# A change to a kernel

A Trainium2 kernel in raw Bass. Each change is traced through the code before it is run; then its result is given, and at the end why.

## The inputs

From the reference program:

~~~python
D_MODEL = 1024
BATCH = 1
SEQ = 512
DEPTH = 2
GRID_W = 64
CTX_LEN = 256
HEAD_DIM = 64
ROPE_THETA = 10000.0
Q_BLOCK = 128
EPS = 1e-6
GLA_HEADS = 4
GLA_DK = 32
GLA_DV = 64
GLA_WIDTH = GLA_HEADS * GLA_DV
GLA_GATE_RANK = 16
GLA_GATE_NORM = 16.0
GLA_CHUNK = 64
MLA_HEADS = 6
MLA_NOPE = 64
MLA_ROPE = 32
MLA_V = 64
MLA_Q_LORA = 256
MLA_KV_LORA = 256
MLA_WIDTH = MLA_HEADS * MLA_V
GQA_HEADS = 6
GQA_KV_HEADS = 2
GQA_GROUP = GQA_HEADS // GQA_KV_HEADS
GQA_WIDTH = GQA_HEADS * HEAD_DIM
D_MIX = GLA_WIDTH + MLA_WIDTH + GQA_WIDTH
GLA_COLS = (GLA_HEADS * GLA_DK, GLA_HEADS * GLA_DK, GLA_WIDTH, GLA_WIDTH, 2 * GLA_GATE_RANK)
MLA_COLS = (MLA_Q_LORA, MLA_KV_LORA, MLA_ROPE, MLA_WIDTH)
GQA_COLS = (GQA_HEADS * HEAD_DIM, GQA_KV_HEADS * HEAD_DIM, GQA_KV_HEADS * HEAD_DIM, GQA_WIDTH)
IN_COLS = GLA_COLS + MLA_COLS + GQA_COLS
D_IN = sum(IN_COLS)
kernel_name = 'hybrid_gla_mla_gqa_diffusion_trunk'
_drawn_inputs = setup_inputs
def setup_inputs(seed: int = 0) -> dict:
    key = jax.random.key(seed)
    ks = jax.random.split(key, 24)
    f32 = jnp.float32
    L = DEPTH
    def nrm(k, shape, s):
        return jax.random.normal(k, shape, f32) * s
    def gain(k, shape):
        return 1.0 + 0.02 * jax.random.normal(k, shape, f32)
    return {
        'x': nrm(ks[0], (BATCH, SEQ, D_MODEL), 1.0),
        'c': nrm(ks[1], (BATCH, D_MODEL), 1.0),
        'ctx': nrm(ks[2], (BATCH, CTX_LEN, D_MODEL), 1.0),
        'c_ctx': nrm(ks[3], (D_MODEL,), 1.0),
        'norm_w': gain(ks[4], (L, D_MODEL)),
        'w_mod': nrm(ks[5], (L, D_MODEL, 3 * D_MODEL), D_MODEL ** -0.5),
        'b_mod': nrm(ks[6], (L, 3 * D_MODEL), 0.01),
        'w_in': nrm(ks[7], (L, D_MODEL, D_IN), D_MODEL ** -0.5),
        'gla_w_a_fwd': nrm(ks[8], (L, GLA_GATE_RANK, GLA_HEADS * GLA_DK), GLA_GATE_RANK ** -0.5),
        'gla_b_a_fwd': nrm(ks[9], (L, GLA_HEADS * GLA_DK), 0.1),
        'gla_w_a_bwd': nrm(ks[10], (L, GLA_GATE_RANK, GLA_HEADS * GLA_DK), GLA_GATE_RANK ** -0.5),
        'gla_b_a_bwd': nrm(ks[11], (L, GLA_HEADS * GLA_DK), 0.1),
        'gla_norm_w': gain(ks[12], (L, GLA_DV)),
        'mla_q_norm_w': gain(ks[13], (L, MLA_Q_LORA)),
        'mla_w_uq': nrm(ks[14], (L, MLA_Q_LORA, MLA_HEADS * (MLA_NOPE + MLA_ROPE)), MLA_Q_LORA ** -0.5),
        'mla_kv_norm_w': gain(ks[15], (L, MLA_KV_LORA)),
        'mla_w_ukv': nrm(ks[16], (L, MLA_KV_LORA, MLA_HEADS * (MLA_NOPE + MLA_V)), MLA_KV_LORA ** -0.5),
        'gqa_q_norm_w': gain(ks[17], (L, HEAD_DIM)),
        'gqa_k_norm_w': gain(ks[18], (L, HEAD_DIM)),
        'w_out': nrm(ks[19], (L, D_MIX, D_MODEL), D_MIX ** -0.5),
        'final_norm_w': gain(ks[20], (D_MODEL,)),
    }
def setup_inputs(seed=0):
    import zlib
    import numpy as np
    out = dict(_drawn_inputs(seed))
    spreads = {}
    factors = {'norm_w': 4.242,
     'b_mod': 3.903,
     'gla_b_a_fwd': 3.726,
     'gla_b_a_bwd': 4.498,
     'gla_norm_w': 8.0,
     'mla_q_norm_w': 8.0,
     'mla_kv_norm_w': 8.0,
     'gqa_q_norm_w': 8.0,
     'gqa_k_norm_w': 8.0,
     'final_norm_w': 2.947}
    for name, (base, spread) in spreads.items():
        noise = np.random.default_rng([zlib.crc32(name.encode()), seed]).standard_normal(out[name].shape)
        drawn = base * np.exp(spread * noise) if base else spread * noise
        out[name] = jnp.asarray(drawn.astype(out[name].dtype))
    for name, factor in factors.items():
        out[name] = (out[name] * factor).astype(out[name].dtype)
    return out
~~~

## The kernel

This version passes the check below. Parts that the changes do not touch are left out, as marked.

~~~python
from contextlib import ExitStack
import numpy as np
import concourse.bass as bass
from concourse import mybir
ALU = mybir.AluOpType
ACT = mybir.ActivationFunctionType
F32 = mybir.dt.float32
F32R = mybir.dt.float32r
BF16 = mybir.dt.bfloat16
I32 = mybir.dt.int32
AX = mybir.AxisListType.X
P = 128
DEPTH = 2
D = 1024
KD = D // P
NC_TOK, NL_TOK = 256, 512
T = NC_TOK + NL_TOK
TILES = T // P
CTX, LAT = (0, NC_TOK), (NC_TOK, NL_TOK)
# ... lines 20 to 22 left out
MLA_H, NOPE, ROPE, LORA = 6, 64, 32, 256
# ... lines 24 to 84 left out
class Tally:
    def __init__(self, before=None):
        self.before = before
# ... lines 88 to 90 left out
    def sem(self, stage):
        if stage not in self.sems:
            self.sems[stage] = self.ctx.enter_context(self.nc.semaphore(stage))
            self.count[stage] = 0
        return self.sems[stage]
    def up(self, stage, *step, by=1):
        s = self.sem(stage)
        self.count[stage] += by
        self.mark[(stage, step)] = self.count[stage]
        return s, by
    def dma(self, stage, *step):
        return self.up(stage, *step, by=16)
    def at(self, stage, *step):
        return self.sem(stage), self.before.mark[(stage, step)] if self.before else 1
    def let_go(self, group, stage, *step):
        self.freed.setdefault(group, []).append((stage, step))
    def bank(self, group):
        return self.before.order.index(group) % RING if self.before else 0
def build(nc, tally, a, out):
    up, dma, at, let_go = tally.up, tally.dma, tally.at, tally.let_go
    with ExitStack() as ctx:
        tally.ctx, tally.nc = ctx, nc
        def sb(name, shape, dt=F32):
            return ctx.enter_context(nc.sbuf_tensor(name, shape, dt))
        def twice(name, shape):
            with nc.sbuf_tensor(name + "_parts", shape, F32R) as parts:
                pass
            return sb(name, shape), parts
        banks = [ctx.enter_context(nc.psum_tensor(f"bank{i}", [P, 512], F32)) for i in range(RING)]
        pv_banks = [ctx.enter_context(nc.psum_tensor(f"pv{i}", [P, 512], F32)) for i in range(2)]
        def ps(*group):
            return banks[tally.bank(group)]
# ... lines 123 to 129 stand in the diff
              for o in (3072, 2048)]
        qbd = [hA[:, 4096 + 512 * d:4608 + 512 * d].rearrange("p (h t) -> p h t", h=4) for d in range(2)]
        Sbd = [hA[:, 5120 + 512 * d:5632 + 512 * d].rearrange("p (c h v) -> p c h v", c=2, h=4)
               for d in range(2)]
        W, w_lo = twice("W", [P, 2, KD, 512])
        XA = sb("XA", [P, TILES * D])
        X = XA[:].rearrange("p (t n) -> p t n", t=TILES)
        Ef = [XA[:, d * T:(d + 1) * T] for d in range(2)]
        ki = [XA[:, (2 + d) * T:(3 + d) * T] for d in range(2)]
        qd = [XA[:, (4 + d) * T:(5 + d) * T] for d in range(2)]
        kd = [XA[:, (6 + d) * T:(7 + d) * T] for d in range(2)]
# ... lines 141 to 143 left out
        YA, y_lo = twice("YA", [P, KD * T])
        xn = YA[:].rearrange("p (t n) -> p t n", t=TILES)
        Y = YA[:].rearrange("p (k t) -> p k t", k=KD)
        glaqk, glaqk_parts = twice("glaqk", [P, 2, T])
        small = sb("small", [P, T])
        cqkv = sb("cqkv", [P, 4, T])
        CQ = cqkv[:].rearrange("p f t -> p (f t)")
        gate = CQ[:, 0:2048].rearrange("p (s n) -> p s n", s=2)
        fnw = CQ[:, 2048:3072]
        gqk, gqk_parts = twice("gqk", [P, 4, T])
        glav, glav_parts = twice("glav", [P, TILES, 256])
# ... lines 155 to 160 stand in the diff
        tz = sb("tz", [P, 2, 512])
        rt = sb("rt", [P, 2, 512])
        cumA = sb("cumA", [P, 2 * T])
        cum = [cumA[:, d * T:(d + 1) * T] for d in range(2)]
        brow = cumA[:, 0:1024].rearrange("p (b n) -> p b n", b=2)
        modrow = cumA[:, 1024:1536]
        w_units = W[:].rearrange("p a k n -> p (a k n)").rearrange("p (b s k n) -> p b s k n", b=2, s=4, k=KD)
# ... lines 168 to 174 stand in the diff
        sel = con[:, C_SEL:C_SEL + 256].rearrange("p (s n) -> p s n", s=2)
        mask = [con[:, c:c + P].bitcast(I32) for c in (C_MF, C_MB)]
        headed = con[:, C_BD:C_BD + GLA_H]
        cosg, sing, tabm = (con[:, c:c + 512] for c in (C_COSG, C_SING, C_TABM))
        ones = sb("ones", [P, P])
        keep = sb("keep", [P, T], BF16)
        eps = sb("eps", [P, 1])
        vec = rt[0:V_ROWS, 0, 0:P]
        vt = sb("vt", [P, V_ROWS])
        vth = sb("vth", [P, V_ROWS])
        ct = sb("ct", [P, 2, 16])
        sc = sb("sc", [P, KD, 32])
        modc = sb("modc", [P, 16, 2])
        mA = sb("mA", [P, KD, 2])
        mB = sb("mB", [P, KD, 2])
        ssx = sb("ssx", [P, TILES])
        rx = sb("rx", [P, TILES])
        dec = sb("dec", [P, 2, NCHUNK])
        on = sq[:, 0, :].rearrange("p (b c) -> p b c", b=2)
        sqo = sq[:, 1, 0:256]
        ss4 = sb("ss4", [P, 2, 4])
# ... lines 196 to 201 stand in the diff
        y_hi, y_lo = (e[:].rearrange("p (k t) -> p k t", k=KD) for e in (y_hi, y_lo))
        h_hi = y_hi
        h_lo = [h_low[:, k, :] for k in range(5)] + [rounded[:, k, :] for k in range(2)] + [y_lo[:, KD - 1, :]]
# ... lines 205 to 209 left out
        heads = list(range(MLA_H + GQA_H))
        def qbs(l):
            return ([(0, 256, 256)] if l < DEPTH - 1 else []) + [(256, 512, T)]
# ... lines 213 to 217 left out
        def lat_of(l):
            return slice(NC_TOK, T) if l == DEPTH - 1 else slice(0, T)
# ... lines 220 to 225 left out
        def prob_reader(l, slot):
            per = sum(nk // P for _, _, nk in qbs(l))
# ... lines 228 to 235 left out
        def _(sp):
            def block_dma(i):
# ... lines 238 to 240 left out
                if i in AFTER_IN:
                    sp.wait_ge(*at("filled", "F", AFTER_IN[i], "z7", LAT))
# ... lines 243 to 245 left out
                sp.dma_start(dst, src[:, :, 512 * b:512 * b + 512]).then_inc(*dma(stage, i))
            def unit_dma(l, u):
# ... lines 248 to 254 left out
                for o, c, n in cols:
                    sp.dma_start(w_units[:, 0, slot, :, o:o + n], src[:, :, c:c + n])\
                        .then_inc(*dma(f"w_unit{slot}", l, u))
            def rows(r, n, src):
                sp.dma_start(vec[r:r + n, :], src).then_inc(*dma("vec_in"))
# ... lines 260 to 268 left out
            for r, name in ((V_GN, "gla_norm_w"), (V_QN, "gqa_q_norm_w"), (V_KN, "gqa_k_norm_w")):
                for half in range(2):
                    sp.dma_start(vec[r:r + 2, half * 64:half * 64 + 64], a[name]).then_inc(*dma("vec_in"))
            sp.dma_start(con[:, C_ID:C_ID + P], a["consts"][:, C_ID:C_ID + P]).then_inc(*dma("ident_in"))
            for t in range(TILES):
                src = a["ctx"][0, t * P:(t + 1) * P, :] if t < 2 else a["x"][0, (t - 2) * P:(t - 1) * P, :]
                sp.dma_start(X[:, t, :], src).then_inc(*dma("x_in", 0))
            for i in range(1, 4):
                block_dma(i)
            sp.dma_start(con[:, P:C_END], a["consts"][:, P:C_END]).then_inc(*dma("con_in"))
# ... lines 279 to 284 left out
        def _(pool):
# ... lines 286 to 289 left out
            pool.memset(vg[:, :, :, 64:128], 1.0).then_inc(*up("pool_init"))
            pool.memset(wa[:], 0.0).then_inc(*up("pool_init", "wa"))
            pool.wait_ge(*at("pool_init", "keep1"))
# ... lines 293 to 304 stand in the diff
                    pool.wait_ge(*at("filled", "ga", l - 1, 1, LAT))
                    pool.wait_ge(*at("filled", "sc", l - 1, heads[-1], 256, TILES - 1))
                pool.dma_start(wa[0:RANK, 0, :], a["gla_w_a_fwd"][l]).then_inc(*dma("wa_in", l))
                pool.dma_start(wa[RANK:2 * RANK, 1, :], a["gla_w_a_bwd"][l]).then_inc(*dma("wa_in", l))
# ... lines 309 to 316 stand in the diff
                for h in range(2):
                    w = w_units[:, 0, 0].rearrange("p k (g b s j) -> p k g b s j", g=4, b=2, s=2)
                    pool.tensor_copy(w[:, :, 3, :, 1 - h, :], w[:, :, 2, :, h, :]).then_inc(*up("swap_kr", l))
                pool.wait_ge(*at("wu_in", l))
# ... lines 321 to 323 left out
                pool.wait_ge(*at("filled", "F", l, "z7", LAT))
                pool.memset(hA[:, 2048:4096], 0.0).then_inc(*up("bd_zero", l))
                def head_ones(b):
                    pool.wait_ge(*at("bd_zero", l))
                    pool.memset(kh[b][96:97, :], 1.0).then_inc(*up("kh_ones", l, b))
                    pool.wait_ge(*at("kr_rope", l))
                    pool.wait_ge(*at("kh_ones", l, b))
                    pool.tensor_copy(kh[b][64:96, :], small[64:96, :]).then_inc(*up("kh_rope", l, b))
                head_ones(0)
                round_k(l, 0)
# ... lines 334 to 341 left out
                            .then_inc(*up("Sbd", l, t, d))
                pool.wait_ge(*at("filled", "o", l, TILES - 1))
                pool.wait_ge(*at("round_k", l, 0))
# ... lines 345 to 354 stand in the diff
                    for s in range(2):
                        pool.dma_start(brow[s:s + 1, b, :], a["b_mod"][l:l + 1, 2048 + 512 * b:2560 + 512 * b])\
# ... lines 357 to 363 stand in the diff
                        pool.wait_ge(*at("k_pad", l, 0, 1))
                    pool.memset(k_low[g][64:96, :].bitcast(F32), 0.0).then_inc(*up("k_pad", l, g, 0))
                    pool.memset(k_low[g][96:97, :].bitcast(F32), 1.0).then_inc(*up("k_pad", l, g, 1))
                pool.wait_ge(*at("k_pad", l, 1, 1))
                for b in range(2):
                    pool.wait_ge(*at("filled", "sc", l, MLA_H + b - 2, 256, TILES - 1))
# ... lines 370 to 377 left out
                pool.wait_ge(*at("pv_filled", l, MLA_H - 1, 256))
                if l == 0:
                    for t in range(TILES):
                        src = a["ctx"][0, t * P:(t + 1) * P, :] if t < 2 else a["x"][0, (t - 2) * P:(t - 1) * P, :]
                        pool.dma_start(X[:, t, :], src).then_inc(*dma("x_back", l))
                else:
                    pool.wait_ge(*at("x_saved", l - 1))
                    for t in range(2, TILES):
                        pool.dma_start(X[:, t, :], x_dram[(t - 2) * P:(t - 1) * P, :]).then_inc(*dma("x_back", l))
                if l == DEPTH - 1:
                    pool.dma_start(fnw, a["final_norm_w"].partition_broadcast(P)).then_inc(*dma("fnw_in"))
                if l < DEPTH - 1:
                    layer_weights(l + 1)
                    for t in range(2, TILES):
                        pool.wait_ge(*at("resid", l, t, 1))
                        pool.dma_start(x_dram[(t - 2) * P:(t - 1) * P, :], X[:, t, :]).then_inc(*dma("x_saved", l))
            for t in range(2, TILES):
                pool.wait_ge(*at("final", t))
                pool.dma_start(out[0, (t - 2) * P:(t - 1) * P, :], X[:, t, :]).then_inc(*dma("stored"))
            pool.wait_ge(*at("stored"))
        @block.scalar
        def _(act):
# ... lines 400 to 402 left out
            def mod_rows(l, b):
                if b < 4:
# ... lines 405 to 407 left out
                    act.activation(modrow, ps("mod", l, b)[:], ACT.Copy).then_inc(*up("modrow", l, b))
                    let_go(("mod", l, b), "modrow", l, b)
                else:
                    for s in range(2):
                        act.wait_ge(*at("filled", "gate", l, b - 4, s))
                        act.activation(gate[:, s, 512 * (b - 4):512 * (b - 3)], ps("gate", l, b - 4, s)[:],
                                       ACT.Copy).then_inc(*up("gate_row", l, b - 4, s))
# ... lines 415 to 440 left out
            for l in range(DEPTH):
# ... lines 442 to 448 left out
                def unit_high(u):
# ... lines 450 to 455 left out
                    act.activation(w_unit_parts[:, 1, slot], w_units[:, 0, slot], ACT.Copy).then_inc(*up("w_high", l, u))
# ... lines 457 to 469 left out
                for item in SEQ:
# ... lines 471 to 492 left out
                    elif item == "ga":
                        for d in range(2):
# ... lines 495 to 499 left out
                            act.wait_ge(*at("g_abs", l, d, LAT))
# ... lines 501 to 537 left out
                    elif item == "kdT":
                        for d in range(2):
                            for half in range(2):
                                act.wait_ge(*at("filled", "kdT", l, d, half))
                                act.wait_ge(*at("gla_factors", l, d))
                                act.activation(kdtok[d][:, 3 * half:3 * half + 3, :],
                                               ps("kdT", l, d, half)[:, 0:384].rearrange("p (t c) -> p t c", t=3),
                                               ACT.Copy).then_inc(*up("kdtok", l, d, half))
                                let_go(("kdT", l, d, half), "kdtok", l, d, half)
                act.preload_act_table_set("natural_log_exp_and_others")
                def o_out(t):
# ... lines 549 to 551 left out
                    act.activation(on[:, t % 2, :], ps("o", l, t)[:, 0:256], ACT.Copy).then_inc(*up("o_copy", l, t))
                    let_go(("o", l, t), "o_copy", l, t)
# ... lines 554 to 559 left out
                def head_in(h):
# ... lines 561 to 563 left out
                    for c in chunks_of("q", l):
                        act.wait_ge(*at("filled", "qp", l, h, c))
                        r = 64 if c == LAT else 96
                        act.activation(qh[b][0:r, c[0]:sum(c)], ps("qp", l, h, c)[0:r, 0:c[1]], ACT.Copy)\
# ... lines 568 to 584 stand in the diff
                        act.activation(k_twice[r][0:64, :], gqk[64 * r:64 * r + 64, 3, :], ACT.Copy)\
                            .then_inc(*up("k_once", l, r))
                    if part == 0:
                        act.wait_ge(*at("gqa_rope", l, 3))
                        act.wait_ge(*at("filled", "sc", l, h - 2, 256, TILES - 1))
                        if g % 2 == 0:
                            if g:
                                act.wait_ge(*at("q_low", l, h - 1))
                            act.activation(rounded[:, 0, lat], gqk[:, g // 2, lat], ACT.Copy)\
                                .then_inc(*up("q_rounded", l, g // 2))
                        act.activation(q_high[b][0:64, lat], src, ACT.Copy).then_inc(*up("q_high", l, h))
                    if part == 2:
                        act.activation(q_both[b][0:64, lat], src, ACT.Copy).then_inc(*up("q_both", l, h))
                def round_q(h):
                    if h >= 1:
                        act.wait_ge(*at("filled", "mx", l, h - 1, 256, TILES - 1, 1))
                    act.wait_ge(*at("q_in", l, h, LAT))
                    act.wait_ge(*at("q_rope", l, h))
                    act.activation(qr[:, lat_of(l)], qh[h % 2][0:96, lat_of(l)], ACT.Copy)\
                        .then_inc(*up("round_q", l, h))
                def recip(h, q0, nq):
# ... lines 606 to 610 left out
                    act.activation(rd[r:r + 64, 0:nq], pv[s:s + 64, 0:nq], ACT.Ln).then_inc(*up("den_ln", l, h, q0))
                    act.wait_ge(*at("den_ln", l, h, q0))
                    act.activation(rd[r:r + 64, 0:nq], rd[r:r + 64, 0:nq], ACT.Exp, scale=-1.0)\
                        .then_inc(*up("recip", l, h, q0))
                    recips.append((l, h, q0))
                def w_high(n, ks):
                    i = W_POS[("out", l, n)]
                    for k in ks:
# ... lines 619 to 628 left out
                        act.activation(w_hi[n][k], W[:, i % 2, k, :], ACT.Copy).then_inc(*up("w_hi", l, n, k))
                def y_high(ks):
                    for k in ks:
                        act.activation(y_hi[:, k, lat_of(l)], Y[:, k, lat_of(l)], ACT.Copy)\
                            .then_inc(*up("y_hi", l, k))
                def neg_max(h):
# ... lines 635 to 641 stand in the diff
                round_q(0)
                for t in out_tiles(l):
                    o_out(t)
# ... lines 645 to 647 left out
                for h in heads:
                    todo = [(q0, nq, kt) for q0, nq, nk in qbs(l) for kt in range(nk // P)]
                    more = h + 1 < len(heads)
                    if more:
                        if h == 0:
                            act.wait_ge(*at("filled", "o", l, TILES - 1))
                        if h + 1 < MLA_H:
# ... lines 655 to 657 left out
                    for j, (q0, nq, kt) in enumerate(todo):
# ... lines 659 to 661 left out
                        act.activation(prob[slot % 4][:, 0:nq], ps("sc", l, h, q0, kt)[:, 0:nq], ACT.Exp,
                                       scale=MLA_SCALE if h < MLA_H else GQA_SCALE)\
                            .then_inc(*up("prob", l, slot))
                        let_go(("sc", l, h, q0, kt), "prob", l, slot)
# ... lines 666 to 668 left out
                        if j == 0 and h + 1 < MLA_H:
                            round_q(h + 1)
                        if j < 2 and more and h + 1 >= MLA_H:
                            gqa_in(h + 1, j + 1)
                        m = mod_of_head(l, h)
                        if m and m[2] < 4 and j == MAX_FROM[l] - 2:
# ... lines 675 to 681 stand in the diff
                            act.wait_ge(*at("y_attn", l, MLA_H - 1, 256))
                            act.wait_ge(*at("y_gla", l, TILES - 1))
                            y_high((0, 1))
# ... lines 685 to 699 left out
        def _(dve):
            dve.wait_ge(*at("filled", "vec"))
            dve.tensor_copy(vt[:], ps("vec")[:, 0:V_ROWS]).then_inc(*up("vec_turned"))
            let_go(("vec",), "vec_turned")
# ... lines 704 to 738 left out
                        dve.wait_ge(*at("filled", "out", l - 1, out_tiles(l - 1)[-1], 1))
# ... lines 740 to 750 left out
            for l in range(DEPTH):
# ... lines 752 to 767 left out
                for item in SEQ:
                    for u in units_split_at(item):
                        unit_low(u)
                    if item == "small":
                        dve.wait_ge(*at("act_proj", l, "small", LAT))
# ... lines 773 to 798 left out
                    elif item[:3] == "tok":
                        for t in [int(item[3])]:
                            dve.wait_ge(*at("glav", l, t))
                            src = ps("tok", l, t)[:, 256:384].rearrange("p (g v) -> p g v", g=2)
                            for half in range(2):
                                dve.tensor_copy(vg[:, t, :, 128 * half:128 * half + 64], src)\
                                    .then_inc(*up("vg", l, t, half))
                            let_go(("tok", l, t), "vg", l, t, 1)
                    elif item == "ga":
                        for d in range(2):
# ... lines 809 to 816 left out
                            dve.wait_ge(*at("g_min", l, d, LAT))
# ... lines 818 to 832 left out
                    elif item == "glamul":
                        dve.wait_ge(*at("act_proj", l, "glaq", LAT))
                        dve.wait_ge(*at("act_proj", l, "glak", LAT))
                        for d in range(2):
# ... lines 837 to 840 left out
                            dve.tensor_copy(dec[:, d, :], Ef[d][:, e:T:CHUNK]).then_inc(*up("gla_dec", l, d))
# ... lines 842 to 863 left out
                    elif item[:4] == "rope":
# ... lines 865 to 871 left out
                        dve.wait_ge(*at("gqa_norm", l, i, LAT))
# ... lines 873 to 890 left out
                def a_in(t, d):
                    dve.wait_ge(*at("filled", "F", l, "z7", LAT))
# ... lines 893 to 929 left out
                def mla_v():
                    dve.wait_ge(*at("vm_ones", l))
                    for t in range(TILES):
                        dve.wait_ge(*at("filled", "vp", l, t))
                        src = ps("vp", l, t)[:, 0:384].rearrange("p (r e v) -> p r e v", r=3, e=2)
# ... lines 935 to 937 left out
                        let_go(("vp", l, t), "vm", l, t, 1)
                def q_rope(h):
                    p = ps("qp", l, h, LAT)
                    dve.wait_ge(*at("q_in", l, h, LAT))
# ... lines 942 to 949 left out
                    let_go(("qp", l, h, LAT), "q_mul", l, h, 1)
# ... lines 951 to 953 left out
                    dve.tensor_tensor(qh[h % 2][64:96, 256:T], rt[64:96, 0, :], rt[64:96, 1, :], ALU.add)\
                        .then_inc(*up("q_rope", l, h))
                def low_parts(h):
                    g, lat = h - MLA_H, lat_of(l)
                    row = 64 * (g % 2)
# ... lines 959 to 965 stand in the diff
                                          rounded[64 * r:64 * r + 64, 1, :].bitcast(F32), ALU.subtract)\
                            .then_inc(*up("k_low", l, r))
# ... lines 968 to 972 left out
                def maxima(h):
                    if h >= 2:
                        dve.wait_ge(*at("filled", "nm", l, h - 2, 256))
                    elif l:
                        dve.wait_ge(*at("filled", "nm", l - 1, 10 + h, 256))
                    for q0, nq, nk in qbs(l):
                        for t in range(q0 // P, (q0 + nq) // P):
                            if q0 == 0:
                                dve.wait_ge(*at("filled", "mx", l, h, q0, t, 0))
                                dve.tensor_reduce(nmx[:, h % 2, t:t + 1], ps("mx", l, h, q0, t, 0)[:, 0:256], AX,
                                                  ALU.max, negate=True).then_inc(*up("part_max", l, h, q0, t, 0))
                                let_go(("mx", l, h, q0, t, 0), "part_max", l, h, q0, t, 0)
                                continue
                            for half in range(2):
                                dve.wait_ge(*at("filled", "mx", l, h, q0, t, half))
                                if h and t == 2 and not half:
                                    dve.wait_ge(*at("neg_max", l, h - 1))
                                dve.tensor_reduce(mxp[:, t, half:half + 1], ps("mx", l, h, q0, t, half)[:, 0:384],
                                                  AX, ALU.max).then_inc(*up("part_max", l, h, q0, t, half))
                                let_go(("mx", l, h, q0, t, half), "part_max", l, h, q0, t, half)
                    dve.wait_ge(*at("part_max", l, h, 256, TILES - 1, 1))
                    dve.tensor_reduce(nmx[:, h % 2, 2:TILES], mxp[:, 2:TILES, :], AX, ALU.max, negate=True)\
                        .then_inc(*up("neg_max", l, h))
                last_y = [None]
                def normalise(h, q0, nq):
# ... lines 998 to 1009 left out
                    dve.tensor_tensor(y, un[r:r + 64, 0:nq], y, ALU.mult).then_inc(*up("y_attn", l, h, q0))
# ... lines 1011 to 1087 left out
        def _(pe):
# ... lines 1089 to 1095 left out
            def close(mm, *group):
                mm.then_inc(*up("filled", *group))
# ... lines 1098 to 1107 left out
            def mod(l, b):
# ... lines 1109 to 1111 left out
                for r in range(2):
                    for j in range(4):
                        k = 4 * r + j
                        mm = pe.matmul(p[32 * j:32 * j + 32, :], sc[:, k, :], W[:, i % 2, k, :], start=(r == 0),
# ... lines 1116 to 1118 left out
            def mod_turn(l, b):
                if b < 4:
                    q = open_("modT", l, b)
                    pe.wait_ge(*at("modrow", l, b))
                    for f in range(4):
                        mm = pe.transpose(q[:, P * f:P * f + P], modrow[:, P * f:P * f + P], ident)
# ... lines 1125 to 1134 left out
            for l in range(DEPTH):
                for k in range(KD):
                    for part, tiles in ((0, (0, 1)), (1, (2, 3, 4, 5))):
                        p = open_("xT", l, k, part)
                        for j, t in enumerate(tiles):
                            pe.wait_ge(*at("xhat", l, t))
                            mm = pe.transpose(p[:, P * j:P * j + P], xn[:, t, P * k:P * k + P], ident)
                        close(mm, "xT", l, k, part)
                for item in SEQ:
                    if item[:3] == "tok":
                        for t in [int(item[3])]:
# ... lines 1146 to 1151 left out
                            for k in range(KD):
                                pe.matmul(o, h_hi[:, k, tok], high[:, :, k, :], start=(k == 0), stop=False)
                                pe.matmul(o, h_hi[:, k, tok], low[:, :, k, :], start=False, stop=False)
                                mm = pe.matmul(o, h_lo[k][:, tok], high[:, :, k, :], start=False, stop=(k == KD - 1))
                            close(mm, "tok", l, t)
                    elif item in UNIT_OF:
# ... lines 1158 to 1160 left out
                        for c in chunks_of(item, l):
                            p = open_("F", l, item, c)
                            for k in range(KD):
# ... lines 1164 to 1167 left out
                                mm = pe.matmul(p[:, 0:c[1]], high[:, k, :], h_lo[k][:, toks], start=False,
                                               stop=(k == KD - 1))
                            close(mm, "F", l, item, c)
                    elif item == "ga":
                        pe.wait_ge(*at("wa_in", l))
                        pe.wait_ge(*at("act_proj", l, "small", LAT))
# ... lines 1174 to 1178 left out
                    elif item[:2] == "ss":
                        j = int(item[2])
                        for c in norm_chunk(item, "q" if j == 0 else "kv", l):
                            p = open_("ss", l, j, c)
                            pe.wait_ge(*at("lora_sq", l, j, c))
                            for f in range(2):
                                mm = pe.matmul(p[:, 0:c[1]], ones[:], sq[:, f, 0:c[1]], start=(f == 0), stop=(f == 1))
                            close(mm, "ss", l, j, c)
                    elif item[:3] == "gss":
                        i = int(item[3])
                        for c in norm_chunk(item, ("gq0", "gq1", "gq2", "gk")[i], l):
                            p = open_("gss", l, i, c)
                            pe.wait_ge(*at("gqa_sq", l, i, c))
                            half = gss_order(l).index((i, c)) % 2
                            close(pe.matmul(p[:, 0:c[1]], blk, sq[:, half, 0:c[1]], start=True, stop=True),
                                  "gss", l, i, c)
                    elif item[:4] == "rope":
                        i = int(item[4])
                        p = open_("rope", l, i)
                        pe.wait_ge(*at("gqa_norm", l, i, LAT))
                        close(pe.matmul(p[:], perm, gqk[:, i, 256:T], start=True, stop=True), "rope", l, i)
                    elif item == "kdT":
                        for d in range(2):
                            pe.wait_ge(*at("gla_kd", l, d))
                            for half in range(2):
                                p = open_("kdT", l, d, half)
                                for j in range(3):
                                    t = 3 * half + j
                                    mm = pe.transpose(p[:, P * j:P * j + P], kd[d][:, t * P:t * P + P], ident)
                                close(mm, "kdT", l, d, half)
                    elif item[:2] == "ds":
                        pe.wait_ge(*at("glav", l, TILES - 1))
                        for d in [int(item[2])]:
                            pe.wait_ge(*at("kdtok", l, d, 1))
                            for par in range(2):
                                p = open_("ds", l, d, par)
                                r = slice(64 * par, 64 * par + 64)
                                for j in range(TILES):
                                    for h in range(GLA_H):
                                        mm = pe.matmul(p[32 * h:32 * h + 32, 64 * j:64 * j + 64],
# ... lines 1219 to 1228 left out
                def gla_o(t):
# ... lines 1230 to 1236 left out
                    for d in range(2):
                        pe.wait_ge(*at("A_masked", l, t, d))
                        for h in range(GLA_H):
                            mm = pe.matmul(p[:, 64 * h:64 * h + 64], Ab[t % 2][d][:, h, :], glav[:, t, 64 * h:64 * h + 64],
                                           start=False, stop=(d == 1), skip_group_check=True)
                    close(mm, "o", l, t)
                def gla_t(t):
                    p = open_("oT", l, t)
                    pe.wait_ge(*at("o_norm", l, t))
                    for f in range(2):
                        mm = pe.transpose(p[:, P * f:P * f + P], on[:, t % 2, P * f:P * f + P], ident)
                    close(mm, "oT", l, t)
                def project_q(h):
                    if h >= MLA_H:
                        return
                    if h == 0:
                        pe.wait_ge(*at("swap_q", l))
                        pe.wait_ge(*at("lora_norm", l, 1, LAT))
                    for c in chunks_of("q", l):
                        p = open_("qp", l, h, c)
                        for f in range(2):
                            mm = pe.matmul(p[:, 0:c[1]], wuq[:, f, h, :], cqkv[:, f, c[0]:sum(c)], start=(f == 0),
# ... lines 1259 to 1270 stand in the diff
                    return [(h, q0, t, half, min(nk, 384)) for q0, nq, nk in qbs(l)
                            for t in range(q0 // P, (q0 + nq) // P) for half in range(-(-nk // 384))]
                def maxes(groups):
                    for h, q0, t, half, n in groups:
                        if h < MLA_H:
                            pe.wait_ge(*at("round_q", l, h))
                            pe.wait_ge(*at("round_k", l, h))
                            q, k = qr, kr
                        else:
                            pe.wait_ge(*at("q_high", l, h))
                            pe.wait_ge(*at("k_once", l, (h - MLA_H) // 3))
                            pe.wait_ge(*at("k_twice", l, (h - MLA_H) // 3))
                            pe.wait_ge(*at("q_pad", l, h % 2))
                            q, k = q_high[h % 2][0:96, :], k_twice[(h - MLA_H) // 3][0:96, :]
                        p = open_("mx", l, h, q0, t, half)
                        close(pe.matmul(p[:, 0:n], q[:, t * P:t * P + P], k[:, n * half:n * half + n],
                                        start=True, stop=True), "mx", l, h, q0, t, half)
                def max_rows(h):
                    pe.wait_ge(*at("neg_max", l, h))
                    for q0, nq, nk in qbs(l):
# ... lines 1291 to 1305 stand in the diff
                pend = []
                def pv(h, q0, nq, kt, nkt, sl):
                    i = pv_index(l, h, q0)
# ... lines 1309 to 1313 left out
                    if h < MLA_H:
                        v = vm[:, kt, h // 2, 64 * e:64 * e + P]
                    else:
                        v = vg[:, kt, (h - MLA_H) // 3, 64 * e:64 * e + P]
# ... lines 1318 to 1320 left out
                    mm = pe.matmul(pv_banks[i % 2][:, 0:nq], v, prob[sl % 4][:, 0:nq], start=(kt == 0),
                                   stop=(kt == nkt - 1))
                    if kt == nkt - 1:
                        mm.then_inc(*up("pv_filled", l, h, q0))
                    else:
                        mm.then_inc(*up("prob_used", l, sl))
# ... lines 1327 to 1343 left out
                for h in heads:
# ... lines 1345 to 1352 left out
                        project_k(h + 1)
                    flush(0)
                    units = [(q0, nq, kt, nk // P) for q0, nq, nk in qbs(l) for kt in range(nk // P)]
# ... lines 1356 to 1362 stand in the diff
                                pe.wait_ge(*at("k_low", l, (h - MLA_H) // 3))
                                pe.wait_ge(*at("k_pad", l, 1, 1))
# ... lines 1365 to 1371 stand in the diff
                            pe.matmul(p[:, 0:nq], k_twice[g][:, keys], q_both[h % 2][:, queries], start=True,
                                      stop=False)
                            mm = pe.matmul(p[:, 0:nq], k_low[g][0:97, keys], q_high[h % 2][0:97, queries],
                                           start=False, stop=True)
                        close(mm, "sc", l, h, q0, kt)
                        pend.append((h, q0, nq, kt, nkt, slot[0]))
# ... lines 1378 to 1388 left out
                for n in range(2):
                    i = W_POS[("out", l, n)]
                    def out_products(p, t, ks):
                        for k in ks:
# ... lines 1393 to 1397 left out
                            mm = pe.matmul(p[:], lo, w_hi[n][k], start=False, stop=(k == KD - 1))
                        return mm
# ... lines 1400 to 1460 left out
~~~

## The check

Each version is built for the chip and then run in the instruction-level simulator with its race detector on. The run must end, and the outputs must be finite and agree with the reference within bounds. A version can fail by a data race, a semaphore race, a deadlock, NaN or inf, wrong values, a read of memory that it has not written, or a refusal by the build. The simulator fills memory that was never written with NaN and refuses most reads of bytes that still belong to an earlier tile.

## Change 1, to the kernel above

~~~diff
--- before.py
+++ after.py
@@ -123,7 +123,6 @@
         hA, y_hi = twice("hA", [P, KD * T])
         hT = hA[:].rearrange("p (k t) -> p k t", k=KD)
         qh = [hA[:, 2 * i * T:(2 * i + 1) * T] for i in range(2)]
-        kh = [hA[:, (2 * i + 1) * T:(2 * i + 2) * T] for i in range(2)]
         prob = [hA[:, 3072 + 512 * i:3584 + 512 * i] for i in range(4)]
         rd, un = hA[:, 5120:5632], hA[:, 5632:6144]
         Ab = [[hA[:, o + 512 * d:o + 512 * d + 512].rearrange("p (h t) -> p h t", h=4) for d in range(2)]
@@ -155,6 +154,7 @@
         vg = sb("vg", [P, TILES, 2, 192])
         wuq, wuq_parts = twice("wuq", [P, 2, MLA_H, 128])
         wukv, wukv_parts = twice("wukv", [P, 2, MLA_H, 128])
+        w_kv = wukv[:].rearrange("p f h c -> p (f h c)").rearrange("p (f s h c) -> p f s h c", f=2, s=2, h=MLA_H)
         wa = sb("wa", [32, 2, P])
         sq, sq_parts = twice("sq", [P, 2, 512])
         rs = sb("rs", [P, 512])
@@ -168,7 +168,7 @@
         w_unit_parts = w_lo[:].rearrange("p a k n -> p (a k n)").rearrange("p (b s k n) -> p b s k n", b=2, s=4, k=KD)
         h_f32 = XA[:].rearrange("p (k t) -> p k t", k=KD)
         rounded = sb("rounded", [P, 2, T], F32R)
-        h_low = sb("h_low", [P, 5, T], F32R)
+        h_low_f32, h_low = twice("h_low", [P, 5, T])
         qr, kr = rounded[0:96, 0, :], rounded[0:96, 1, :]
         con = sb("con", [P, C_END])
         ident, blk, perm = con[:, C_ID:C_ID + P], con[:, C_BLK:C_BLK + P], con[:, C_PERM:C_PERM + P]
@@ -196,6 +196,7 @@
         mxp = sb("mxp", [P, TILES, 2])
         nmx = sb("nmx", [P, 2, TILES])
         x_dram = nc.dram_tensor("x_between_layers", [NL_TOK, D], F32, kind="Internal").ap()
+        kh = [hA[:, T:2 * T], h_low_f32[:, 0, :], hA[:, 3 * T:4 * T]]
         q_both, q_high = ([y_hi[:, (2 * i + o) * T:(2 * i + o + 1) * T] for i in range(2)] for o in range(2))
         k_twice, k_low = ([e[:].rearrange("p f h c -> p (f h c)")[:, o * T:(o + 1) * T]
                            for e in (wuq_parts, wukv_parts)] for o in range(2))
@@ -293,12 +294,12 @@
             pool.memset(keep[:, 0:T:CHUNK], 0.0).then_inc(*up("pool_init", "end"))
             def round_k(l, h):
                 pool.wait_ge(*at("k_in", l, h, LAT))
-                pool.wait_ge(*at("kh_rope", l, h % 2))
+                pool.wait_ge(*at("kh_rope", l, h % 3))
                 if h >= 1:
                     pool.wait_ge(*at("filled", "mx", l, h - 1, 256, TILES - 1, 1))
                 elif l:
                     pool.wait_ge(*at("filled", "out", l - 1, TILES - 1, 1))
-                pool.tensor_copy(kr, kh[h % 2][0:96, :]).then_inc(*up("round_k", l, h))
+                pool.tensor_copy(kr, kh[h % 3][0:96, :]).then_inc(*up("round_k", l, h))
             def layer_weights(l):
                 pool.wait_ge(*at("pool_init", "wa"))
                 if l:
@@ -309,8 +310,9 @@
                 for f in range(2):
                     pool.dma_start(wuq[:, f, :, 0:96], a["mla_w_uq"][l, f * P:(f + 1) * P, :].rearrange(
                         "p (h c) -> p h c", h=MLA_H)).then_inc(*dma("wu_in", l))
-                    pool.dma_start(wukv[:, f, :, :], a["mla_w_ukv"][l, f * P:(f + 1) * P, :].rearrange(
-                        "p (h c) -> p h c", h=MLA_H)).then_inc(*dma("wu_in", l))
+                    for half in range(2):
+                        pool.dma_start(w_kv[:, f, half], a["mla_w_ukv"][l, f * P:(f + 1) * P, :].rearrange(
+                            "p (h s c) -> p s h c", h=MLA_H, s=2)[:, half]).then_inc(*dma("wu_in", l))
             layer_weights(0)
             for l in range(DEPTH):
                 pool.wait_ge(*at("w_unit0", l, 0))
@@ -345,10 +347,11 @@
                 pool.memset(vm[:, :, :, 64:128], 1.0).then_inc(*up("vm_ones", l))
                 pool.wait_ge(*at("vm_ones", l))
                 head_ones(1)
+                head_ones(2)
                 pool.wait_ge(*at("kd_exp", l, 1))
                 if l:
                     pool.wait_ge(*at("modrow_gate", l - 1, 1))
-                pool.wait_ge(*at("kh_rope", l, 1))
+                pool.wait_ge(*at("kh_rope", l, 2))
                 pool.memset(brow, 0.0).then_inc(*up("brow_zero", l))
                 pool.wait_ge(*at("brow_zero", l))
                 for b in range(2):
@@ -357,7 +360,7 @@
                             .then_inc(*dma("brow_in", l))
                 for h in heads[1:MLA_H]:
                     round_k(l, h)
-                pool.wait_ge(*at("filled", "kp", l, MLA_H - 1, LAT))
+                pool.wait_ge(*at("filled", "qp", l, MLA_H - 1, LAT))
                 pool.wait_ge(*at("round_k", l, MLA_H - 1))
                 for g in range(2):
                     if g:
@@ -568,17 +571,19 @@
                             .then_inc(*up("q_in", l, h, c))
                         if c == CTX:
                             let_go(("qp", l, h, c), "q_in", l, h, c)
-                    for c in (CTX, LAT):
+                    for c in (CTX, LAT) if h % 2 == 0 else ():
                         act.wait_ge(*at("filled", "kp", l, h, c))
-                        act.activation(kh[b][0:64, c[0]:sum(c)], ps("kp", l, h, c)[0:64, 0:c[1]], ACT.Copy)\
-                            .then_inc(*up("k_in", l, h, c))
-                        let_go(("kp", l, h, c), "k_in", l, h, c)
+                        for e in range(2):
+                            act.activation(kh[(h + e) % 3][0:64, c[0]:sum(c)],
+                                           ps("kp", l, h, c)[64 * e:64 * e + 64, 0:c[1]], ACT.Copy)\
+                                .then_inc(*up("k_in", l, h + e, c))
+                        let_go(("kp", l, h, c), "k_in", l, h + 1, c)
                 def gqa_in(h, part):
                     g, lat, b = h - MLA_H, lat_of(l), h % 2
                     src = gqk[64 * (g % 2):64 * (g % 2) + 64, g // 2, lat]
                     if part == 1 and g == 0:
                         act.wait_ge(*at("filled", "mx", l, MLA_H - 1, 256, TILES - 1, 1))
-                        act.wait_ge(*at("filled", "kp", l, MLA_H - 1, LAT))
+                        act.wait_ge(*at("filled", "qp", l, MLA_H - 1, LAT))
                         act.activation(rounded[:, 1, :], gqk[:, 3, :], ACT.Copy).then_inc(*up("k_high", l))
                     if part == 1 and g < 2:
                         r = g
@@ -635,7 +640,7 @@
                     for q0, nq, nk in qbs(l):
                         act.wait_ge(*at("filled", "nm", l, h, q0))
                         queries = (qh if h < MLA_H else q_high)[h % 2]
-                        act.activation(queries[96:97, q0:q0 + nq], ps("nm", l, h, q0)[96:97, 0:nq], ACT.Copy)\
+                        act.activation(queries[96:97, q0:q0 + nq], ps("nm", l, h, q0)[0:1, 0:nq], ACT.Copy)\
                             .then_inc(*up("nm_row", l, h, q0))
                         let_go(("nm", l, h, q0), "nm_row", l, h, q0)
                 head_in(0)
@@ -675,7 +680,7 @@
                             mod_rows(*m[1:])
                         if m and m[2] >= 4 and j == MAX_FROM[l] + 1:
                             act.wait_ge(*at("filled", "vp", l, TILES - 1))
-                            act.wait_ge(*at("filled", "kp", l, MLA_H - 1, LAT))
+                            act.wait_ge(*at("filled", "qp", l, MLA_H - 1, LAT))
                             mod_rows(*m[1:])
                         if h == heads[-1] and j == TILES - 1:
                             act.wait_ge(*at("filled", "sc", l, h - 1, 256, TILES - 1))
@@ -959,7 +964,7 @@
                     if g < 2:
                         r = g
                         dve.wait_ge(*at("k_high", l))
-                        dve.wait_ge(*at("filled", "kp", l, MLA_H - 1, LAT))
+                        dve.wait_ge(*at("filled", "qp", l, MLA_H - 1, LAT))
                         dve.tensor_copy(k_twice[r][64:P, :], gqk[64 * r:64 * r + 64, 3, :])\
                             .then_inc(*up("k_twice", l, r))
                         dve.tensor_tensor(k_low[r][0:64, :], gqk[64 * r:64 * r + 64, 3, :],
@@ -1259,12 +1264,12 @@
                                            stop=(f == 1))
                         close(mm, "qp", l, h, c)
                 def project_k(h):
-                    if h >= MLA_H:
+                    if h >= MLA_H or h % 2:
                         return
                     for c in (CTX, LAT):
                         p = open_("kp", l, h, c)
                         for f in range(2):
-                            mm = pe.matmul(p[0:64, 0:c[1]], wukv[:, f, h, 0:64], cqkv[:, 2 + f, c[0]:sum(c)],
+                            mm = pe.matmul(p[:, 0:c[1]], w_kv[:, f, 0, h:h + 2].rearrange("p h c -> p (h c)"), cqkv[:, 2 + f, c[0]:sum(c)],
                                            start=(f == 0), stop=(f == 1))
                         close(mm, "kp", l, h, c)
                 def max_groups(h):
@@ -1291,15 +1296,14 @@
                         p = open_("nm", l, h, q0)
                         for j in range(nq // P):
                             t = q0 // P + j
-                            mm = pe.matmul(p[96:97, P * j:P * j + P], nmx[:, h % 2, t:t + 1], ident, start=True,
-                                           stop=True)
+                            mm = pe.transpose(p[0:1, P * j:P * j + P], nmx[:, h % 2, t:t + 1], ident)
                         close(mm, "nm", l, h, q0)
                 def values(tiles):
                     for t in tiles:
                         p = open_("vp", l, t)
                         for f in range(2):
                             mm = pe.matmul(p[:, 0:384].rearrange("p (h v) -> p h v", h=MLA_H),
-                                           cqkv[:, 2 + f, t * P:t * P + P], wukv[:, f, :, 64:128],
+                                           cqkv[:, 2 + f, t * P:t * P + P], w_kv[:, f, 1],
                                            start=(f == 0), stop=(f == 1))
                         close(mm, "vp", l, t)
                 slot = [0]
@@ -1356,7 +1360,7 @@
                     for j, (q0, nq, kt, nkt) in enumerate(units):
                         if kt == 0:
                             pe.wait_ge(*at("nm_row", l, h, q0))
-                            pe.wait_ge(*at("kh_ones", l, 1))
+                            pe.wait_ge(*at("kh_ones", l, 2))
                             if h >= MLA_H:
                                 pe.wait_ge(*at("q_both", l, h))
                                 pe.wait_ge(*at("q_low", l, h))
@@ -1365,7 +1369,7 @@
                         p = open_("sc", l, h, q0, kt)
                         keys, queries = slice(kt * P, kt * P + P), slice(q0, q0 + nq)
                         if h < MLA_H:
-                            mm = pe.matmul(p[:, 0:nq], kh[h % 2][0:97, keys], qh[h % 2][0:97, queries],
+                            mm = pe.matmul(p[:, 0:nq], kh[h % 3][0:97, keys], qh[h % 2][0:97, queries],
                                            start=True, stop=True)
                         else:
                             g = (h - MLA_H) // 3
~~~

### Trace

1. The diff, hunk by hunk.
- Lines 123 and 196: `kh` goes from two to three buffers: `hA[:, T:2T]`, `h_low_f32[:, 0, :]`, `hA[:, 3T:4T]`.
- Line 155: `w_kv`, a regrouped view of `wukv`.
- Line 168: `h_low` becomes a `twice` pair.
- Line 293: `round_k` indexes `h % 3`.
- Line 309: the `wukv` load is split into K and V halves on `wu_in`.
- Line 345: `head_ones(2)` is added; the wait before `brow` moves to `kh_rope` 2.
- Lines 357, 568, 675, 959: waits on `kp` of head 5 become waits on `qp` of head 5.
- Line 568: `head_in` drains `kp` for even heads, into two buffers.
- Lines 635 and 1291: `nm` becomes a transpose to partition 0.
- Line 1259: `project_k` makes two heads per matmul.
- Line 1291 (second part), 1356, 1365: `values`, the wait on `kh_ones` 2, and the score operand.

2. Weight view. `wukv` holds 2 x 6 x 128 = 1536 floats per partition, and `w_kv` splits them as f=2, s=2, h=6, c=64, which is 1536. The load takes source column h*128 + s*64 + c through `"p (h s c) -> p s h c"` and `[:, half]`, giving [128, 6, 64], the shape of `w_kv[:, f, half]`. Each layer now issues six DMAs on `wu_in`, and `up` overwrites the mark, so `at("wu_in", l)` is the count after the last. Every byte of `wukv` is written. `values` reads `w_kv[:, f, 1]`, the V half in head order, as `wukv[:, f, :, 64:128]` did.

3. Paired projection. For h = 0, 2, 4 the stationary slice `w_kv[:, f, 0, h:h + 2]` is 128 contiguous columns; the output is 128 partitions by 256 or 512 fp32, at most one bank. Rows 0:64 hold head h and rows 64:128 head h+1. The scalar engine copies `[64 * e:64 * e + 64]` to rows 0:64, shifting partitions 64 to 0, as the printed `k_once` copy does for r=1. The bank is released on `k_in` of h+1, the later copy on the same strict-FIFO queue. Does every `k_in` mark exist? Heads 0,1 come at h=0, 2,3 at h=2 and 4,5 at h=4, so all six that `round_k` awaits exist.

4. Rotation of `kh`.
- `head_in(0)` writes buffers 0 and 1, `head_in(2)` writes 2 and 0, `head_in(4)` writes 1 and 2.
- Could `head_in(2)` overwrite buffer 0 while head 0 is still scored? It is issued in the loop of head 1. The opening waits of `head_in` are left out, but `qh[b]` of head h-2 is overwritten in the same function, so the unchanged query copy needs the scores of h-2 finished. The function's queue order puts the K copies after that copy.
- With scores of head 0 finished, buffer 0 is free. At h=4, scores of head 2 are finished, hence those of head 1, so buffers 1 and 2 are free.
- `round_k` of the old head also read the buffer; `mx` waits for it, and the negated maximum and the scores follow `mx`. That reader is ordered as well.

5. Constant rows. `head_ones` writes row 96 and rows 64:96 of each buffer once a layer; the K copies touch only rows 0:64, so head 3 finds buffer 0's rows intact. Buffer 2 lies at columns 2304:3072, over `Ab` at 2048:3072. `head_ones(2)` comes after `at("filled", "o", l, TILES - 1)`, and the scalar engine has the same wait at h == 0 before `head_in(2)`. Rope rows reach PE through `round_k`, which waits `kh_rope` h%3, and ones through `kh_ones` 2, last in pool order. The ordering is complete.

6. The new home `h_low_f32[:, 0, :]`. It shares bytes with `h_low[:, 0, :]`, that is `h_lo[0]`, read by the input projections. Is the first K copy after them? It waits for `filled` of `kp`, and PE matmuls complete in program order (the Trainium skill's TensorE page); `kp` follows the SEQ loop. The pool waits on z7 before its first `head_ones`. In the next layer, the DVE rewrites the low parts from `xT`, whose `filled` count is above all scores of the previous layer; pool and scalar writes were themselves awaited by PE. Whether lines 205 to 209 put other data there is not printed, so no fault can be drawn. The allocation shape stays [128, 5, 768], so space does not grow.

7. Overlap with GQA operands. `q_high[0]` covers buffer 0 and `q_high[1]` covers buffer 2. Buffer 0 now last serves head 3, and head 6 writes after scores of head 4. Buffer 2 last serves head 5; head 7 writes after scores of head 5 (`h - 2`). The pool's padding loop has `MLA_H + b - 2`, that is heads 4 and 5. Both waits cover the new owners.

8. Replaced waits. Do waits on `qp` of head 5 cover the last K projection? `kp` now ends at head 4, issued before `project_q(5)`; `filled` is one counter raised by PE in order, so it is covered. `k_twice[1]` and `k_low[1]` overlay `wukv`, which `values` also reads. Its call is left out; a fault would need it between the `qp` and the old `kp` of head 5, which nothing printed shows. The gate rows additionally wait for `vp`.

9. The `nm` row. `pe.transpose(p[0:1, ...], nmx[:, ...], ident)` takes [128, 1] to [1, 128], fp32 in and out. It gives each partition's value along the row, the same as the former product with the identity. Each chunk has disjoint columns; clearing bits over the bank leaves earlier data (PSUM page). The scalar copy reads partition 0 and writes partition 96, both quadrant starts, and `ps(...)[0:1]` matches the written row. The closing increment sits on the last transpose.

10. Progress. Pool `head_ones(2)` adds no wait on anything later than `head_ones(1)` had. `round_k(1)` finds its `k_in` earlier than before. PE opens three fewer pairs of `kp` groups, and the scalar engine drains them in the same places; ring numbers are recomputed from `order`. No new cycle shows.

11. Weighing. No certain fault is found. The riskiest new access is the K copy into `h_low` plane 0, closed by the `kp` fill on one side and the next layer's `xT` chain on the other. Next is the overlay on `wukv`, closed by `qp` of head 5 as far as printed. The forecast is that the version passes, with the hidden users of `h_low` and the place of `values` as residual risk.

Verdict before the run: it passes the check (chance of passing: 83 in 100).

### Result

The version passed the check. It also gave the right result on a Trainium2 chip.

## Why change 1 passed

A near version failed with a data race:

~~~text
RaceCondition: Single-core race (core 0)
WRITE(wuq_parts) without proper synchronization with prior op READ(wuq) which is PE instruction #1601, but this WRITE is only synchronized with PE instructions through #1597.
Prior Instruction I-6837 :  PE Matmult out=[dt.float32@bank0_set:[[512, 128], [1, 512]]] in=[dt.float32@cqkv_set+1024:[[3072, 128], [1, 512]], dt.float32@wuq_set+1408:[[1536, 128], [1, 128]]] start_tensor_calc=False stop_tensor_calc=True tile_size=(128, 128) tile_position=(0, 0)  update:S[filled]++1
Current Instruction I-314 :  PL Memset wait:S[round_k]>=6 out=[dt.float32@wuq_parts_set+99072:[[1536, 32], [1, 768]]] mode=Const constant=0  update:S[k_pad]++1
~~~

From that version to this one:

~~~diff
--- before.py
+++ after.py
@@ -361,5 +361,5 @@
                 for h in heads[1:MLA_H]:
                     round_k(l, h)
-                pool.wait_ge(*at("filled", "kp", l, MLA_H - 2, LAT))
+                pool.wait_ge(*at("filled", "qp", l, MLA_H - 1, LAT))
                 pool.wait_ge(*at("round_k", l, MLA_H - 1))
                 for g in range(2):
@@ -584,5 +584,5 @@
                     if part == 1 and g == 0:
                         act.wait_ge(*at("filled", "mx", l, MLA_H - 1, 256, TILES - 1, 1))
-                        act.wait_ge(*at("filled", "kp", l, MLA_H - 2, LAT))
+                        act.wait_ge(*at("filled", "qp", l, MLA_H - 1, LAT))
                         act.activation(rounded[:, 1, :], gqk[:, 3, :], ACT.Copy).then_inc(*up("k_high", l))
                     if part == 1 and g < 2:
@@ -681,5 +681,5 @@
                         if m and m[2] >= 4 and j == MAX_FROM[l] + 1:
                             act.wait_ge(*at("filled", "vp", l, TILES - 1))
-                            act.wait_ge(*at("filled", "kp", l, MLA_H - 2, LAT))
+                            act.wait_ge(*at("filled", "qp", l, MLA_H - 1, LAT))
                             mod_rows(*m[1:])
                         if h == heads[-1] and j == TILES - 1:
@@ -965,5 +965,5 @@
                         r = g
                         dve.wait_ge(*at("k_high", l))
-                        dve.wait_ge(*at("filled", "kp", l, MLA_H - 2, LAT))
+                        dve.wait_ge(*at("filled", "qp", l, MLA_H - 1, LAT))
                         dve.tensor_copy(k_twice[r][64:P, :], gqk[64 * r:64 * r + 64, 3, :])\
                             .then_inc(*up("k_twice", l, r))
~~~

The easiest place to break is the overlay on the query weights. `twice` puts `wuq_parts` on the bytes of `wuq`, and `k_twice[0]` and `k_low[0]` are slices of `wuq_parts`. Each `qp` matmul reads `wuq[:, f, h, :]`, so the pool may not pad `k_low[0]` before head 5's last `qp` matmul is done.

With keys made in pairs, the last `kp` belongs to head 4. The near version's pool waited for that and for `round_k`, and neither covers head 5's `qp`. The message names the pair. PE #1601 reads `wuq` at 1408 = 768 + 5·128, which is f = 1, head 5, with 512 columns. The pool memset writes `wuq_parts` at 99072 = 64·1536 + 768, which is `k_low[0][64:96, :]`. The memset was ordered only through #1597.

The line that holds it is `pool.wait_ge(*at("filled", "qp", l, MLA_H - 1, LAT))`. The counter `filled` rises at the closing matmul, and the Trainium skill's TensorE page has matmuls complete in program order, so this wait covers #1601 and head 4's earlier `kp`. In the kernel before change 1 the wait named head 5's own `kp`, likely issued after head 5's `qp`; the printed loop is incomplete there.

The rule, an ordered path from the last reader to an overlaying writer, comes from the message. The chip run was right for this version; the near version on a chip is not run.

The trace in hindsight. Step 8 decided it, but only in part. It asked whether waits on `qp` of head 5 "cover the last K projection" and looked at `k_twice[1]` and `k_low[1]` over `wukv`. It left out `k_twice[0]` and `k_low[0]` over `wuq`, whose last reader is that very `qp`; this is the pair the near run reports. Step 11 repeats the gap by naming the "overlay on `wukv`". 

Steps 4, 6 and 8 rested on left-out lines: the opening waits of `head_in`, other users of `h_low`, and the call of `values`. The pass shows that no fault arose in any of the three in this version.

To carry over. When projections are paired so that the last one comes earlier, check each wait that named the old last one against every overlaid buffer, including those read by another projection that the old wait covered only by queue order.
